# A change to a kernel

A Trainium2 kernel in Tile. Each change is traced through the code before it is run; then its result is given, and at the end why.

## The inputs

From the reference program:

~~~python
D_MODEL = 1024
BATCH = 1
SEQ = 512
DEPTH = 1
DEC_BATCH = 8
DEC_SEQ = 1
PAST_LEN = 2048
PAGE_SIZE = 128
N_HEADS = 16
HEAD_DIM = D_MODEL // N_HEADS
N_KV_HEADS = 4
GROUP = N_HEADS // N_KV_HEADS
KV_W = N_KV_HEADS * HEAD_DIM
D_CONV = D_MODEL
CONV_WIDTH = 31
D_FF = 4 * D_MODEL
CMP_STRIDE = 16
CMP_LEN = 2 * CMP_STRIDE
SLC_BLOCK = 64
SLC_RATIO = SLC_BLOCK // CMP_STRIDE
N_SEL = 16
WINDOW = 512
NSA_Q_BLOCK = 16
EPS = 1e-6
IN_SIZES = (2 * D_CONV, N_HEADS * HEAD_DIM) + (KV_W,) * 6 + (3 * N_HEADS, D_MODEL, D_MODEL)
IN_OFFSETS = tuple(int(v) for v in np.cumsum(IN_SIZES)[:-1])
D_IN = sum(IN_SIZES)
F32 = jnp.float32
kernel_name = "hybrid_conformer_nsa_decode_step"
~~~

The reference program's inputs, by name, type and shape:

~~~text
x_prompt: float32 [1, 512, 1024]
x_sample: float32 [8, 1, 1024]
cache_cmp_kv: float32 [1, 160, 128, 2, 4, 64]
cache_slc_kv: float32 [1, 160, 128, 2, 4, 64]
state_win_kv: float32 [1, 8, 512, 2, 4, 64]
state_conv: float32 [1, 8, 30, 1024]
page_table: int32 [8, 16]
ln1_g: float32 [1, 1024]
w_in: float32 [1, 1024, 6704]
cmp_pos: float32 [1, 32, 2, 64]
cmp_w: float32 [1, 32, 2]
cmp_w1: float32 [1, 2, 64, 64]
cmp_w2: float32 [1, 2, 64, 64]
conv_w: float32 [1, 31, 1024]
conv_b: float32 [1, 1024]
conv_ln_g: float32 [1, 1024]
conv_ln_b: float32 [1, 1024]
w_conv_pw: float32 [1, 1024, 1024]
w_out: float32 [1, 1024, 1024]
ln2_g: float32 [1, 1024]
w_up: float32 [1, 1024, 4096]
w_down: float32 [1, 4096, 1024]
lnf_g: float32 [1024]
~~~

## The kernel

This version passes the check below. Parts that the changes do not touch are left out, as marked.

~~~python
from contextlib import ExitStack, nullcontext
import numpy as np
import concourse.bass as bass
import concourse.tile as tile
from concourse import mybir
from concourse.bass import ds
from concourse._compat import with_exitstack
F32 = mybir.dt.float32
F32R = mybir.dt.float32r
I32 = mybir.dt.int32
AF = mybir.ActivationFunctionType
OP = mybir.AluOpType
AX = mybir.AxisListType
PSUM = bass.MemoryType.PSUM
P = 128
NP_ = 512
NB = 8
T = NP_ + NB
HT = T // 2
D = 1024
KD = D // P
NH = 16
NKV = 4
HD = 64
CW = 31
FF = 4096
EPS = 1e-6
FILL = 3000
KTS_B, SG_B, UY_B = 2, 4, 10
SC_D = (0, 1, 2, 3)
PS1 = {"psd": 2, "pss": 2, "pst": 3, "pso": 1}
PS2 = {"psd": 3, "psx": 3, "psy": 2}
PS3 = {"psd": 4, "pst": 4}
PP_B, DH_B, TQ_B, PT_B, BM_B = 2, 1, 1, 2, 1
SORDER = (8, 9, 0, 1, 2, 3, 4, 5, 6, 7)
RT_E = lambda nc: nc.gpsimd
PRI_C, PRI_S = 2000, 500
W_P, W_D, W_S, W_D2, W_C = 72, 60, 90, 24, 64
BIG = 1e30
FLOOR = 1e25
QS = -(HD ** -0.5)
C_U = 0
C_Q = 2048
C_KC, C_VC, C_KS, C_VS, C_KW, C_VW = (3072 + 256 * i for i in range(6))
C_NG = 4608
C_GC = 4656
C_GA = 5680
def shape_constants():
    f = np.float32
    c = {}
    c["ident"] = np.eye(P, dtype=f)
    p = np.arange(P)
    dist = p[:, None] + 384 - np.arange(512)[None, :]
    c["dbase"] = np.where(dist >= 0, dist, BIG).astype(f)
    t = (np.arange(4)[:, None] * P + p[None, :]).T
    dist = t[:, :, None] - (16 * np.arange(32) + 31)[None, None, :]
    c["dcmp"] = np.where(dist >= 0, dist, BIG).astype(f)
    slopes = np.power(f(2.0), (-8.0 * np.arange(1, NH + 1, dtype=f) / NH).astype(f)).astype(f)
    c["slope"] = np.broadcast_to(slopes, (P, NH)).copy()
    past = 2048
    m = np.arange(P)
    sm = slopes[m % NH][:, None, None]
    p_ = np.arange(P)[None, None, :]
# ... lines 64 to 74 left out
    c["scb"] = np.tile(scb, (4, 1)).astype(f)
# ... lines 76 to 85 left out
    c["iof"] = np.concatenate([(p % 8 * 4)[:, None] + np.arange(4)[None, :], p[:, None] // 8 == np.arange(16)[None, :]],
                              axis=1).astype(f)
    return c
@with_exitstack
def hybrid_layer(ctx: ExitStack, tc: tile.TileContext, I, C, O):
# ... lines 91 to 101 left out
    kv_tok = lambda a: a[0, 0].rearrange("(t p) j h d -> p t j h d", p=P)
    act, dve, pool, pe = nc.scalar, nc.vector, nc.gpsimd, nc.tensor
    def f32(ap):
        return ap.bitcast(F32)
    def area(name, bufs=1, side="left"):
        st = ExitStack()
        return st, st.enter_context(tc.tile_pool(name=name, bufs=bufs, side=side, reuse_waits="tile"))
    consts = ctx.enter_context(tc.tile_pool(name="consts", bufs=1))
    keep_s, keep = area("keep")
    wt_s, wts = area("wts", bufs=2)
# ... lines 112 to 114 left out
    PS = {}
    def phase(name, bufs):
        if PS:
            PS["st"].close()
        PS["st"] = ctx.enter_context(ExitStack())
        PS["p"] = PS["st"].enter_context(tc.tile_pool(name=name, bufs=1, space=PSUM, reuse_waits="tile"))
        PS["n"] = bufs
    def pstile(shape, name, tag):
        return PS["p"].tile(shape, F32, name=name, tag=tag, bufs=PS["n"][tag])
    def psd(name="psd"):
        return pstile([P, HT], name, "psd")
    def pss(shape, name="pss"):
        return pstile(shape, name, "pss")
    def pst(shape, name="pst"):
        return pstile(shape, name, "pst")
    def pso(shape, name="pso"):
        return pstile(shape, name, "pso")
    def psx(shape, name="psx"):
        return pstile(shape, name, "psx")
    def psy(shape, name="psy"):
        return pstile(shape, name, "psy")
    phase("ps1", PS1)
    def const(shape, name, dt=F32):
        return consts.tile(shape, dt, name=name)
    def hold(shape, name, dt=F32):
        return keep.tile(shape, dt, name=name)
    ini, init = area("init")
    def once(shape, name, dt=F32):
        return init.tile(shape, dt, name=name)
    def bcast(ap, n):
        return bass.AP(tensor=ap.tensor, offset=ap.offset, ap=[[0, P], [1, n]])
    def newton(r, v, tmp):
        dve.tensor_mul(tmp, r, r)
        dve.tensor_mul(tmp, tmp, v)
        dve.tensor_scalar(tmp, tmp, -0.5, 1.5, op0=OP.mult, op1=OP.add)
        dve.tensor_mul(r, r, tmp)
    xts = []
# ... lines 152 to 163 left out
    ones = const([P, P], "ones")
    pool.memset(ones, 1.0 / D)
    pti = once([P, NB, 16], "pti", I32)
    nc.scalar.dma_start(pti.rearrange("p b a -> p (b a)"), bcast(I["page_table"], 16 * NB))
# ... lines 168 to 172 left out
    vr = once([40, P], "vr")
    wc = const([P, 32, 2], "wc")
    wp = once([32, 2], "wp")
    pos2 = once([32, 2, 2, HD], "pos2")
    w1bd = const([P, 2, P], "w1bd")
    w2r = once([P, 2, P], "w2r")
    pool.memset(w1bd, 0.0)
    pool.memset(w2r, 0.0)
    w2bd = const([P, 2, P], "w2bd")
    cwr = once([CW, D], "cwr")
    slope = plp.tile([P, NH], F32, name="slope")
    dbase = plp.tile([P, 512], F32, name="dbase")
    dcmp = plp.tile([P, 4, 32], F32, name="dcmp")
# ... lines 186 to 190 left out
    def small_loads():
        nc.sync.dma_start(wc, bcast(I["cmp_w"], 64).rearrange("p (w j) -> p w j", j=2))
        nc.sync.dma_start(wp, I["cmp_w"][0])
        for r in range(2):
# ... lines 195 to 220 left out
    def gather(cache, b, q, g):
        pool.indirect_dma_start(out=g.rearrange("p r f -> p (r f)"), out_offset=None, in_=cache,
                                in_offset=bass.IndirectOffsetOnAxis(ap=gix[:, b, q:q + 1], axis=0))
# ... lines 224 to 227 left out
    def norm1():
        def stats(js):
# ... lines 230 to 241 left out
            newton(rs[:, 0, c], rs[:, 1, c], rs[:, 2, c])
        def scale(j):
            n = P if j < 4 else NB
            dve.scalar_tensor_tensor(xts[j][:n], xts[j][:n], rs[:n, 0, j:j + 1], g1b[:n], op0=OP.mult, op1=OP.mult)
        def turn(j):
            n = P if j < 4 else NB
            for kk in range(2):
                ps = pst([P, 4, P])
                for k in range(4):
                    c = (4 * kk + k) * P
                    pe.transpose(ps[:, k, :n], xts[j][:n, c:c + P], ident[:n, :n])
                oh = hH[:, 4 * kk:4 * kk + 4, P * j:P * j + n]
                act.copy(oh, ps[:, :, :n])
                last = dve.tensor_sub(hL[:, 4 * kk:4 * kk + 4, P * j:P * j + n], ps[:, :, :n], f32(oh))
            return last
        stats((0, 1, 2))
        scale(0)
        scale(1)
        turn(0)
        scale(2)
        turn(1)
        stats((3, 4))
        turn(2)
        scale(3)
        scale(4)
        turn(3)
        last = turn(4)
        dve.tensor_tensor(pta, pti, iof[:, None, 4:].to_broadcast([P, NB, 16]), op=OP.mult)
        dve.tensor_reduce(ptf, pta, axis=AX.X, op=OP.add)
        for b in range(NB):
            dve.scalar_tensor_tensor(gix[:, b], ptf[:, b:b + 1].to_broadcast([P, 4]), 32.0, iof[:, :4], op0=OP.mult, op1=OP.add)
        return last
    hH = hp.tile([P, KD, T], F32R, name="hH", tag="H")
    hL = hp.tile([P, KD, T], F32R, name="hL", tag="L")
    early = {}
    def wfetch(w, pieces, r0=0):
        raw = wts.tile([P, KD, P], F32, name="wraw")
        o = 0
        for c, n in pieces:
            nc.sync.dma_start(raw[:, :, o:o + n], w[r0:r0 + D, c:c + n].rearrange("(k p) c -> p k c", p=P))
            o += n
        return raw
    def wload(w, pieces, r0=0, low=pool):
        raw = early.pop(pieces[0][0], None) or wfetch(w, pieces, r0)
        o = sum(n for c, n in pieces)
        wh = wts.tile([P, KD, P], F32R, name="wh")
        wl = wts.tile([P, KD, P], F32R, name="wl")
        act.copy(wh[:, :, :o], raw[:, :, :o])
        low.tensor_tensor(wl[:, :, :o], raw[:, :, :o], f32(wh[:, :, :o]), op=OP.subtract)
        return wh, wl
    def dense(wh, wl, aH, aL, evac, n=P):
        for hf in range(2):
            ps = psd()
            c = HT * hf
            for k in range(KD):
                pe.matmul(ps[:n], wh[:, k, :n], aH[:, k, c:c + HT], start=(k == 0), stop=False)
                pe.matmul(ps[:n], wh[:, k, :n], aL[:, k, c:c + HT], start=False, stop=False)
                pe.matmul(ps[:n], wl[:, k, :n], aH[:, k, c:c + HT], start=False, stop=(k == KD - 1))
            evac(hf, c, ps)
    def pcols(hf):
        return (0, HT) if hf == 0 else (HT, NP_ - HT)
    Qz = hold([P, 2, NB, 32], "Qz")
    pool.memset(Qz, 0.0)
    KX = hold([P, 2, 16], "KX")
    news = hold([NB, 2, 512], "news")
    gtok = hold([P, 4, 48], "gtok")
    gs16 = hold([32, 3, NB], "gs16")
    gbh = hold([P, 2], "gbh")
    pool.memset(gbh, 0.0)
    ckD = plp.tile([P, NKV, 2, 32], F32R, name="ckD")
    VcD = plp.tile([32, NKV, P], F32R, name="VcD")
    compK = plp.tile([P, 2, NB, P], F32, name="compK")
# ... lines 314 to 318 left out
    def temp(name):
        return temps.tile([P, T], F32, name=name, tag="temp")
    def cmp_kv(ap):
        kvc = qk("kvc")
        kvs = ap.tile([P, 4, NB], F32, name="kvs")
        for f in range(4):
            wh, wl = wload(w_in, [((C_KC, C_VC)[f // 2] + P * (f % 2), P)])
            def ev(hf, c, ps):
                p0, n = pcols(hf)
                act.copy(kvc[:, f, p0:p0 + n], ps[:, :n])
                if hf == 1:
                    dve.tensor_copy(kvs[:, f], ps[:, n:])
            dense(wh, wl, hH, hL, ev)
            yield
        for t in range(5):
            n = P if t < 4 else NB
            ps = pst([P, 4, P])
            for f in range(4):
                pe.transpose(ps[:n, f, :], kvc[:, f, P * t:P * t + P] if t < 4 else kvs[:, f], ident)
            tok = temp("tok")[:, :NP_]
            act.copy(tok[:n], ps[:n].rearrange("p f c -> p (f c)"))
            if t < 4:
                nc.sync.dma_start(o_cmp_p[0, 0, P * t:P * t + P].rearrange("t j h d -> t (j h d)"), tok)
            else:
                nc.sync.dma_start(o_cmp_s[0, :, 0].rearrange("b j h d -> b (j h d)"), tok[:NB])
        yield
        pf = ap.tile([P, 2, 2, 2, 32], F32, name="pf")
        for j in range(2):
            for s in range(2):
                for h in range(2):
                    v = kvc[:, 2 * j + h, :NP_].rearrange("p (c w) -> p c w", w=16)
                    tmp = temp("ptmp")[:, :NP_].rearrange("p (c w) -> p c w", w=16)
                    dve.tensor_tensor(tmp, v, wc[:, 16 * s:16 * s + 16, j][:, None, :].to_broadcast([P, 32, 16]),
                                      op=OP.mult)
                    dve.tensor_reduce(pf[:, s, j, h], tmp, axis=AX.X, op=OP.add)
        for j in range(2):
            dve.tensor_scalar(pf[:, 0, j], pf[:, 0, j], pev[:, j:j + 1], None, op0=OP.add)
        a = pf[:, 0].rearrange("p j h c -> p (j h) c")
        b_ = pf[:, 1].rearrange("p j h c -> p (j h) c")
# ... lines 358 to 360 left out
        hid = ap.tile([P, 2, 64], F32, name="hidp")
        for j in range(2):
            pe.matmul(ps[:, j], w1bd[:, j], pf[:, 0, j].rearrange("p h c -> p (h c)"), start=True, stop=True)
        act.activation(hid, ps, AF.Tanh, scale=0.5)
        dve.scalar_tensor_tensor(hid, hid, 1.0, ps, op0=OP.add, op1=OP.mult)
        ps = pst([P, 2, 32])
        pe.matmul(ps.rearrange("p h c -> p (h c)"), w2bd[:, 0], hid[:, 0], start=True, stop=True)
        for s in range(2):
            for d in range(2):
                act.copy(ckD[64 * d:64 * d + 64, s:4:2, 0], ps[64 * s:64 * s + 64])
                dve.tensor_sub(ckD[64 * d:64 * d + 64, s:4:2, 1], ps[64 * s:64 * s + 64],
                               f32(ckD[64 * d:64 * d + 64, s:4:2, 0]))
        ps = pst([32, 2, P])
        for h in range(2):
            pe.matmul(ps[:, h], hid[:, 1, 32 * h:32 * h + 32], w2bd[:, 1], start=True, stop=True)
        pv = ps.rearrange("p h (s f) -> p (h s) f", s=2)
        act.copy(VcD[:, :, :HD], pv)
        dve.tensor_sub(VcD[:, :, HD:], pv, f32(VcD[:, :, :HD]))
        yield
    def ngates():
        wh, wl = wload(w_in, [(C_NG, 48)])
        ngT = temp("ngT")
        def ev(hf, c, ps):
            act.activation(ngT[:48, c:c + HT], ps[:48], AF.Tanh, scale=0.5)
        dense(wh, wl, hH, hL, ev, n=48)
        dve.tensor_scalar(ngT[:48], ngT[:48], 0.5, 0.5, op0=OP.mult, op1=OP.add)
        ps = pst([P, 4, 48])
        for t in range(4):
            pe.transpose(ps[:, t], ngT[:48, P * t:P * t + P], ident[:48, :48])
        act.copy(gtok, ps)
        for r in range(3):
            for d in range(2):
                nc.sync.dma_start(gs16[16 * d:16 * d + 16, r], ngT[16 * r:16 * r + 16, NP_:])
        for b in range(NB):
            nc.sync.dma_start(gbh[32 * (b % 4):32 * (b % 4) + 16, b // 4:b // 4 + 1], ngT[0:16, NP_ + b:NP_ + b + 1])
        yield
    QC, KV = {}, {}
    def project(g):
        t4 = qk("qkv")
        qc, kv = t4[:, :2], t4[:, 2:]
        kt, vtok = kv[:, 0], kv[:, 1, :NP_].rearrange("p (t r d) -> p t r d", t=4, r=2)
        half, s_ = divmod(g, 2)
        for t in range(2):
            wh, wl = wload(w_in, [(C_Q + 256 * g + P * t, P)])
            def ev(hf, c, ps):
                act.activation(qc[:, t, c:c + HT], ps, AF.Copy, scale=QS)
                if hf == 1:
                    for s in range(2):
                        act.copy(Qz[64 * s_:64 * s_ + 64, half, :, 4 * g + 2 * t + s], qc[64 * s:64 * s + 64, t, NP_:])
            dense(wh, wl, hH, hL, ev)
            yield
        for j in range(2):
            wh, wl = wload(w_in, [((C_KS, C_VS)[j] + 64 * g, 64), ((C_KW, C_VW)[j] + 64 * g, 64)])
            if j == 1:
                kt = temp("kt")
            dense(wh, wl, hH, hL, lambda hf, c, ps: act.copy(kt[:, c:c + HT], ps))
            if j == 0:
                dve.tensor_copy(KX[64 * s_:64 * s_ + 64, half, 0:8], kt[0:64, NP_:])
            yield
            ps = pst([P, 4, P])
            for t in range(4):
                pe.transpose(ps[:, t], kt[:, P * t:P * t + P], ident)
            tok = vtok if j == 1 else temp("tok")[:, :NP_].rearrange("p (t r d) -> p t r d", t=4, r=2)
            act.copy(tok.rearrange("p t r d -> p t (r d)"), ps)
            for r, o in enumerate((o_slc_p, o_win_p)):
                nc.sync.dma_start(kv_tok(o)[:, :, j, g], tok[:, :, r])
            ps = pst([NB, P])
            pe.transpose(ps, kt[:, NP_:], ident)
            for r in range(2):
                dve.tensor_copy(news[:, r, 256 * j + 64 * g:256 * j + 64 * g + 64], ps[:, 64 * r:64 * r + 64])
            if j == 1:
                QC[g], KV[g] = qc, kv
            yield
    def attend(g, ap):
        while g not in QC:
            yield
        rt = ap.tile([P, 8, NP_], F32R, name="rt")
        vt = ap.tile([P, 4, 2, P], F32R, name="vt")
        qc, kv = QC[g], KV[g]
        vtok = kv[:, 1, :NP_].rearrange("p (t r d) -> p t r d", t=4, r=2)
        for r in range(2):
            a = 64 * r
            act.copy(rt[a:a + 64, 4 + 2 * r], kv[a:a + 64, 0, :NP_])
            dve.tensor_sub(rt[a:a + 64, 5 + 2 * r], kv[a:a + 64, 0, :NP_], f32(rt[a:a + 64, 4 + 2 * r]))
        nc.sync.dma_start(f32(rt[64:128, 4:6]), f32(rt[0:64, 4:6]))
        nc.sync.dma_start(f32(rt[0:64, 6:8]), f32(rt[64:128, 6:8]))
        for hh in range(4):
            a, o = 64 * (hh % 2), 64 - 64 * (hh % 2)
            act.copy(rt[a:a + 64, hh], qc[a:a + 64, hh // 2, :NP_])
            RT_E(nc).tensor_tensor(rt[o:o + 64, hh], qc[a:a + 64, hh // 2, :NP_], f32(rt[a:a + 64, hh]), op=OP.subtract)
        act.copy(vt[:, :, :, :HD], vtok)
        RT_E(nc).tensor_tensor(vt[:, :, :, HD:], vtok, f32(vt[:, :, :, :HD]), op=OP.subtract)
        yield
        for hh in range(4):
            h = 4 * g + hh
            dh = ap.tile([P, 512], F32, name="dh", bufs=DH_B)
            dc = ap.tile([P, 4, 32], F32, name="dc", bufs=2)
            pool.tensor_scalar(dh, dbase, slope[:, h:h + 1], 1.0, op0=OP.mult, op1=OP.mult)
            pool.tensor_scalar(dc, dcmp, slope[:, h:h + 1], 1.0, op0=OP.mult, op1=OP.mult)
            po = pso([P, 512])
            for r in range(-1, 2):
                st = ap.tile([P, 3, 4], F32, name="st", bufs=4)
                mn, sm, rr = st[:, 0], st[:, 1], st[:, 2]
                if r < 0:
                    pc = ap.tile([P, 4, 32], F32, name="pc", bufs=2)
                    psc = pss([P, 4, 32])
                    ph = [pc[:, i] for i in range(4)]
                else:
                    pp = ap.tile([P, 1280], F32, name="pp", bufs=PP_B)
                    ph = [pp[:, 64 * i * (i + 1):64 * (i + 1) * (i + 2)] for i in range(4)]
                for i in range(4):
                    nk = P * (i + 1)
                    q = rt[:, hh, P * i:P * i + P]
                    if r >= 0 and i != 1:
                        pb = pss([P, 512])
                    ps = psc[:, i] if r < 0 else pb[:, P:P + nk] if i == 1 else pb[:, :nk]
                    for l in range(2):
                        k = ckD[:, g, l] if r < 0 else rt[:, 4 + 2 * r + l, :nk]
                        pe.matmul(ps, q, k, start=(l == 0), stop=(l == 1))
                    bias = dc[:, i] if r < 0 else dh[:, 384 - P * i:512]
                    dve.tensor_tensor_reduce(out=ph[i], in0=ps, in1=bias, scale=1.0, scalar=FLOOR, op0=OP.add, op1=OP.min,
                                             accum_out=mn[:, i:i + 1])
                    act.activation(ph[i], ph[i], AF.Exp, scale=-1.0, bias=mn[:, i:i + 1], accum_out=sm[:, i:i + 1])
                    if r >= 0:
                        yield
# ... lines 486 to 488 left out
                for i in range(4):
                    if i in SC_D:
                        dve.tensor_scalar(ph[i], ph[i], rr[:, i:i + 1], None, op0=OP.mult)
                    else:
                        pool.tensor_scalar(ph[i], ph[i], rr[:, i:i + 1], 1.0, op0=OP.mult, op1=OP.mult)
                for js in ((0,), (1,), (2, 3)) if r >= 0 else ((0,),):
                    n = P if r >= 0 else 32
                    ps = pst([P, 512])
                    off, o = {}, 0
                    for j in js:
                        off[j] = o
                        for i in range(j, 4):
                            pe.transpose(ps[:n, o:o + P], ph[i][:, P * j:P * j + n], ident)
                            o += P
                    pt = ap.tile([P, 2, 512], F32R, name="pt", bufs=PT_B)
                    act.copy(pt[:n, 0, :o], ps[:n, :o])
                    dve.tensor_sub(pt[:n, 1, :o], ps[:n, :o], f32(pt[:n, 0, :o]))
                    for j in js:
                        v = vt[:, j, r] if r >= 0 else VcD[:, g]
                        for l in range(2):
                            pe.matmul(po[:, P * j:], v, pt[:n, l, off[j]:off[j] + P * (4 - j)], start=(r < 0 and l == 0),
                                      stop=(r == 1 and j == 3 and l == 1), skip_group_check=True)
                    yield
            oc = ap.tile([P, NP_], F32, name="oc", bufs=2)
            a = 64 * (hh % 2)
            act.copy(oc[a:a + 64], po[64 - a:128 - a])
            dve.tensor_add(attnT[a:a + 64, 2 * g + hh // 2, :NP_], po[a:a + 64], oc[a:a + 64])
            yield
    def pool_cache(pp):
        for b in range(NB):
            pl = pp.tile([P, 4, P], F32, name="pl")
            for _ in range(1):
                acc = pp.tile([P, 2, 2, 256], F32, name="acc")
                for q in range(4):
                    g = pp.tile([P, 4, 512], F32, name="cg", bufs=2)
                    gather(cache_c, b, q, g)
                    for r in range(4):
                        for s in range(2):
                            for j in range(2):
                                w = 16 * s + 4 * q + r
                                x = g[:, r, 256 * j:256 * j + 256]
                                if q == 0 and r == 0:
                                    dve.tensor_scalar(acc[:, s, j], x, wc[:, w, j:j + 1], None, op0=OP.mult)
                                else:
                                    dve.scalar_tensor_tensor(acc[:, s, j], x, wc[:, w, j:j + 1], acc[:, s, j],
                                                             op0=OP.mult, op1=OP.add)
                    yield
                ps = pst([P, 4, P])
                for f in range(4):
                    pe.transpose(ps[:, f], acc[:, 0].rearrange("p j f -> p (j f)")[:, P * f:P * f + P], ident)
                for j in range(2):
                    act.activation(pl[:, 2 * j:2 * j + 2], ps[:, 2 * j:2 * j + 2], AF.Identity, bias=pev[:, j:j + 1])
                ps = pst([P, 4, P])
                for f in range(4):
                    pe.transpose(ps[:, f], acc[:, 1].rearrange("p j f -> p (j f)")[:, P * f:P * f + P], ident)
                dve.tensor_add(pl[:, :, :127], pl[:, :, :127], ps[:, :, 1:])
                yield
            for j in range(2):
                for h in range(2):
                    ps = pst([P, P])
                    pe.matmul(ps, w1bd[:, j], pl[:, 2 * j + h], start=True, stop=True)
                    hid = pp.tile([P, P], F32, name="hidc", bufs=2)
                    act.activation(hid, ps, AF.Tanh, scale=0.5)
                    dve.scalar_tensor_tensor(hid, hid, 1.0, ps, op0=OP.add, op1=OP.mult)
                    ps = pst([P, P])
                    if j == 0:
                        pe.matmul(ps, w2bd[:, 0], hid, start=True, stop=True)
                        act.copy(compK[:, h, b], ps)
                    else:
                        pe.matmul(ps, hid, w2bd[:, 1], start=True, stop=True)
                        act.copy(compV[:, b, P * h:P * h + P], ps)
                    yield
    def sample_cmp(bp):
        bt = lambda shape, name: bp.tile(shape, F32, name=name)
# ... lines 563 to 578 left out
        for u in range(2):
            dve.tensor_tensor_reduce(out=pc[:, u], in0=ps[:, u], in1=scb, scale=1.0, scalar=FLOOR, op0=OP.add, op1=OP.min,
                                     accum_out=sv[:, u, 0:1])
            act.activation(pc[:, u], pc[:, u], AF.Exp, scale=-1.0, bias=sv[:, u, 0:1], accum_out=sv[:, u, 1:2])
        dve.tensor_scalar(sv[:, :, 1:2], sv[:, :, 1:2], 1e-30, None, op0=OP.max)
        dve.reciprocal(sv[:, :, 2:3], sv[:, :, 1:2])
# ... lines 585 to 597 left out
        dve.tensor_add(sc[:, 0], sc[:, 0], at(6))
        dve.scalar_tensor_tensor(sc[:, 1], sc[:, 0], 2.0, at(3), op0=OP.mult, op1=OP.add)
        dve.tensor_add(sc[:, 1], sc[:, 1], at(7))
        a = sc[:, 1][:, None, :].to_broadcast([32, 30, 30])
# ... lines 602 to 605 left out
        dve.tensor_add(gt, gt, eq)
        dve.tensor_reduce(sc[:, 0], gt, axis=AX.X, op=OP.add)
        m32 = bt([32, 32], "m32")
        dve.memset(m32, 0.0)
        dve.tensor_scalar(m32[:, 1:31], sc[:, 0], 13.0, BIG, op0=OP.is_ge, op1=OP.mult)
        ps = psx([P, NB, 32])
        for b in range(NB):
            pe.matmul(ps[:, b], eb[:, b], m32, start=True, stop=True)
        dve.tensor_copy(msk, ps)
        nc.sync.dma_start(o_slc_s[0, :, 0].rearrange("b j h d -> b (j h d)"), news[:, 0])
        yield
    class Sample:
        def __init__(self, sp):
            self.sp = sp
            t = lambda sh, n: sp.tile(sh, F32, name=n)
            self.acc = t([P, NB + 2, 256], "sacc")
            self.st = t([P, 2, NB + 2], "sst")
            self.sn = t([32, 2, NB], "snew")
# ... lines 624 to 630 left out
        def first(self):
            ps = psx([P, 2, NB])
            for h in range(2):
                pe.transpose(ps[:, h], self.w0[:, P * h:P * h + P], ident[:NB, :NB])
            dve.tensor_copy(KX[:, :, 8:16], ps)
            ps = psx([32, NB, 2])
            for b in range(NB):
                for h in range(2):
                    pe.matmul(ps[:, b], Qz[:, h, b], KX[:, h, b:b + 9:8], start=(h == 0), stop=(h == 1))
            dve.tensor_copy(self.sn[:, 0], ps[:, :, 0])
            dve.tensor_scalar(self.sn[:, 1], ps[:, :, 1], self.sb_row, None, op0=OP.add)
            yield
        def cached(self, b, q):
            g = self.sp.tile([P, 4, 512], F32, name="sg", bufs=SG_B)
            gather(cache_s, b, q, g)
            return g
        def window(self, b):
            g = self.sp.tile([P, 4, 512], F32, name="sg", bufs=SG_B)
            sw = state_win.rearrange("b l f -> (b l) f")
            nc.sync.dma_start(g[:112], sw[512 * b + 1:512 * b + 449].rearrange("(p r) f -> p r f", r=4))
            nc.sync.dma_start(g[112:127], sw[512 * b + 449:512 * b + 509].rearrange("(p r) f -> p r f", r=4))
            nc.sync.dma_start(g[127:128, 0:3], sw[512 * b + 509:512 * b + 512].rearrange("(p r) f -> p r f", p=1))
            nc.sync.dma_start(g[127:128, 3], news[b:b + 1, 1])
            nc.sync.dma_start(o_win_s[0, b].rearrange("(p r) j h d -> p r (j h d)", r=4), g)
            return g
        def attend(self, col):
            sp, st = self.sp, self.st
            if col < NB:
                bias = sp.tile([P, 4, P], F32, name="bm", tag="bm", bufs=BM_B)
                pool.tensor_tensor(bias.rearrange("p r (n k) -> p r n k", n=32),
                                   self.sb_slc.rearrange("p r (n k) -> p r n k", n=32),
                                   msk[:, col][:, None, :, None].to_broadcast([P, 4, 32, 4]), op=OP.add)
            else:
                bias = self.sb_win
            gs = []
            pq = psy([P, 512])
            for i in range(4):
                b = col if col < NB else 4 * (col - NB) + i
                g = self.cached(b, i) if col < NB else self.window(b)
                gs.append(g)
                kt = []
                for h in range(2):
                    kt.append(sp.tile([P, 512], F32, name="kts", bufs=KTS_B))
                    ps = psx([P, 4, P])
                    for r in range(4):
                        pe.transpose(ps[:, r], g[:, r, P * h:P * h + P], ident)
                    act.copy(kt[h], ps.rearrange("p r k -> p (r k)"))
                for h in range(2):
                    pe.matmul(pq[32 * i:32 * i + 32], Qz[:, h, b], kt[h], start=(h == 0), stop=(h == 1))
                yield
            t = sp.tile([P, 512], F32, name="tq", bufs=TQ_B)
            dve.tensor_tensor_reduce(out=t, in0=pq, in1=bias.rearrange("p r k -> p (r k)"), scale=1.0, scalar=FLOOR,
                                     op0=OP.add, op1=OP.min, accum_out=st[:, 0, col:col + 1])
            act.activation(t, t, AF.Exp, scale=-1.0, bias=st[:, 0, col:col + 1], accum_out=st[:, 1, col:col + 1])
            ps = psx([P, 4, P])
            for r in range(4):
                pe.transpose(ps[:, r], t[:, P * r:P * r + P], ident)
            pt = sp.tile([P, 4, P], F32, name="spt", bufs=TQ_B)
            act.copy(pt, ps)
            yield
            po = psy([P, 256])
            for i in range(4):
                for r in range(4):
                    pe.matmul(po[32 * i:32 * i + 32], pt[:, r, 32 * i:32 * i + 32], gs[i][:, r, 256:], start=(r == 0),
                              stop=(r == 3))
                yield
            act.copy(self.acc[:, col], po)
            yield
        def finish(self):
            st, sn = self.st, self.sn
            t = lambda sh, n: self.sp.tile(sh, F32, name=n)
# ... lines 702 to 732 left out
            rN = self.sp.tile([NB, 2, NB, NH], F32, name="rN", tag="bm", bufs=BM_B)
# ... lines 734 to 765 left out
    U, Y = {}, {}
    cdone = []
    def uytile(name):
        return uy.tile([P, 552], F32, name=name, tag="uy", bufs=UY_B)
    def u_proj():
        for k in range(KD):
            ah = temp("ah")
            wh, wl = wload(w_in, [(C_U + P * k, P)])
            dense(wh, wl, hH, hL, lambda hf, c, ps: act.activation(ah[:, c:c + HT], ps, AF.Copy, scale=0.5))
            yield
            wh, wl = wload(w_in, [(C_U + D + P * k, P)])
            tb = temp("tb")
            u = uytile("u")
            pool.memset(u[:, :30], 0.0)
            def ev(hf, c, ps):
                act.activation(tb[:, c:c + HT], ps, AF.Tanh, scale=0.5)
                dve.scalar_tensor_tensor(u[:, 30 + c:30 + c + HT], tb[:, c:c + HT], 1.0, ah[:, c:c + HT], op0=OP.add,
                                         op1=OP.mult)
            dense(wh, wl, hH, hL, ev)
            act.copy(uT30[:, k], u[:, 512:550])
            U[k] = u
            yield
    def conv_taps(ks, share, tp=None):
        for k in ks:
            while k not in U:
                yield
            u = U[k]
            y = Y[k] = uytile("y")
            yk = y[:, :NP_]
            if share:
                act.activation(yk, u[:, 0:NP_], AF.Identity, scale=cwT[:, k, 0:1], bias=cbv[:, k:k + 1])
            else:
                dve.tensor_scalar(yk, u[:, 0:NP_], cwT[:, k, 0:1], cbv[:, k:k + 1], op0=OP.mult, op1=OP.add)
            for w in range(1, CW):
                if share:
                    tm = tp.tile([P, NP_], F32, name="ctm", bufs=2)
                    act.activation(tm, u[:, w:w + NP_], AF.Copy, scale=cwT[:, k, w:w + 1])
                    pool.tensor_tensor(yk, yk, tm, op=OP.add)
                else:
                    dve.scalar_tensor_tensor(yk, u[:, w:w + NP_], cwT[:, k, w:w + 1], yk, op0=OP.mult, op1=OP.add)
                if w % 4 == 0:
                    yield
            cdone.append(k)
    def conv_sample(bp):
        stT = bp.tile([P, KD, NB, 30], F32, name="stT")
        for a in range(2):
            sr = bp.tile([120, D], F32, name="sr")
            nc.sync.dma_start(sr, state_conv[4 * a:4 * a + 4].rearrange("b w c -> (b w) c"))
            for kk in range(2):
                ps = psx([P, 4, 120])
                for k in range(4):
                    c = P * (4 * kk + k)
                    pe.transpose(ps[:, k], sr[:, c:c + P], ident[:120, :120])
                last = act.copy(stT[:, 4 * kk:4 * kk + 4, 4 * a:4 * a + 4], ps.rearrange("p k (b w) -> p k b w", b=4))
        with tc.issue_after(last.ins):
            nc.scalar.dma_start(o_conv_s[0, :, 0:29], state_conv[:, 1:30])
        yield
        for k in range(KD):
            pool.tensor_tensor(stT[:, k], stT[:, k], cwT[:, k, None, 0:30].to_broadcast([P, NB, 30]), op=OP.mult)
        ys = bp.tile([P, 2, KD, NB], F32, name="ys")
        for k in range(KD):
            dve.tensor_reduce(ys[:, 0, k], stT[:, k], axis=AX.X, op=OP.add)
        dve.tensor_tensor(ys[:, 1], uT30[:, :, 30:38], cwT[:, :, 30:31].to_broadcast([P, KD, NB]), op=OP.mult)
        dve.tensor_add(ys[:, 0], ys[:, 0], ys[:, 1])
        for k in range(KD):
            dve.tensor_scalar(Y[k][:, NP_:T], ys[:, 0, k], cbv[:, k:k + 1], None, op0=OP.add)
        ct = bp.tile([38, D], F32, name="ct")
        for kk in range(2):
            ps = psx([38, 4, P])
            for k in range(4):
                pe.transpose(ps[:, k], uT30[:, 4 * kk + k], ident)
            act.copy(ct[:, 512 * kk:512 * kk + 512], ps.rearrange("p k c -> p (k c)"))
        nc.sync.dma_start(o_conv_p[0, 0], ct[:30])
        nc.sync.dma_start(o_conv_s[0, :, 29], ct[30:38])
        yield
    def colmean(src, eps, out, psum_tile):
        acc = temp("cacc")
        prev = src(0)
        for k in range(1, KD):
            dve.tensor_add(acc, prev, src(k))
            prev = acc
        for hf in range(2):
            ps = psum_tile([P, HT])
            pe.matmul(ps, ones, acc[:, HT * hf:HT * hf + HT], start=True, stop=True)
            dve.tensor_scalar(out[:, HT * hf:HT * hf + HT], ps, eps, None, op0=OP.add)
    def square(src, name):
        t = temp(name)
        act.activation(t, src, AF.Square)
        return t
    def conv_norm(cH, cL):
        mean = temp("mean")
# ... lines 857 to 868 left out
        for k in range(KD):
            dve.tensor_mul(Y[k][:, :T], Y[k][:, :T], rv)
            th = temp("th")
            v = temp("vv")
            act.activation(v, Y[k][:, :T], AF.Identity, scale=half_ln[:, k:k + 1], bias=half_ln[:, 8 + k:9 + k])
            act.activation(th, v, AF.Tanh)
            dve.scalar_tensor_tensor(v, th, 1.0, v, op0=OP.add, op1=OP.mult)
            act.copy(cH[:, k], v)
            dve.tensor_sub(cL[:, k], v, f32(cH[:, k]))
            yield
    def gate_attn():
        for k in range(KD):
            wh, wl = wload(w_in, [(C_GA + P * k, P)])
            ga = temp("ga")
            def ev(hf, c, ps):
                act.activation(ga[:, c:c + HT], ps, AF.Tanh, scale=0.5)
                p0, n = pcols(hf)
                a = attnT[:, k, p0:p0 + n]
                dve.scalar_tensor_tensor(a, ga[:, p0:p0 + n], 1.0, a, op0=OP.add, op1=OP.mult)
            dense(wh, wl, hH, hL, ev)
            dve.tensor_scalar(sA[:, k], ga[:, NP_:], 1.0, None, op0=OP.add)
            yield
    def gate_conv():
        for k in range(KD):
            wh, wl = wload(w_in, [(C_GC + P * k, P)])
            gc = GC[k] = gcp.tile([P, T], F32, name="gc", bufs=KD)
            dense(wh, wl, hH, hL, lambda hf, c, ps: act.activation(gc[:, c:c + HT], ps, AF.Tanh, scale=0.5))
            yield
    def merge(cH, cL, mH, mL):
        for k in range(KD):
            gc = GC[k]
            wh, wl = wload(w_pw, [(P * k, P)])
            def ev(hf, c, ps):
                g = gc[:, c:c + HT]
                dve.scalar_tensor_tensor(g, g, 1.0, ps, op0=OP.add, op1=OP.mult)
                dve.tensor_add(g, attnT[:, k, c:c + HT], g)
                act.activation(mH[:, k, c:c + HT], g, AF.Copy, scale=0.5)
                dve.scalar_tensor_tensor(mL[:, k, c:c + HT], g, 0.5, f32(mH[:, k, c:c + HT]), op0=OP.mult, op1=OP.subtract)
            dense(wh, wl, cH, cL, ev)
            yield
    def run(*gens):
        gens = [[g, n, 0.0] for g, n in gens]
        while gens:
            e = min(gens, key=lambda e: (e[2] + 0.5) / e[1])
            try:
                next(e[0])
                e[2] += 1
            except StopIteration:
                gens.remove(e)
    def seq(*gens):
        for g in gens:
            yield from g
    def urgent(g, n):
        while True:
            h = tc.high_priority(offset=n) if n else nullcontext()
            with h:
                try:
                    next(g)
                except StopIteration:
                    return
            yield
    class low_priority:
        def __enter__(self):
            self.g = tc.high_priority(offset=-FILL)
            self.g.__enter__()
        def __exit__(self, *a):
            self.g.__exit__(*a)
    def filler(g):
        while True:
            with low_priority():
                try:
                    next(g)
                except StopIteration:
                    return
            yield
    for c in (C_KC, C_KC + P):
        early[c] = wfetch(w_in, [(c, P)])
    with tc.manual_schedule():
        last = norm1()
    small_loads()
    small_prep()
    ini.close()
    def after_start(g):
        while True:
            with tc.issue_after(last.ins):
                try:
                    next(g)
                except StopIteration:
                    return
            yield
    qk_s, qkp = area("qkp")
    def qk(name):
        return qkp.tile([P, 4, T], F32, name=name, tag="qk", bufs=2)
    pa, ap = area("ap")
    pl2_s, plp2 = area("plp2", side="right")
    def project_all():
        yield from cmp_kv(plp2)
        yield from ngates()
        for g in range(NKV):
            yield from project(g)
    run((seq(*[attend(g, ap) for g in range(NKV)]), 4 * (1 + 4 * 15)), (project_all(), W_D),
        (after_start(pool_cache(plp2)), W_P))
    pl2_s.close()
    pa.close()
    qk_s.close()
    phase("ps2", PS2)
    uy_s, uy = area("uy")
    gc_s, gcp = area("gcp")
    sA = gcp.tile([P, KD, NB], F32, name="sA")
    GC = {}
    cc = []
    def sample_stage():
        cs, cp_ = area("cmpp", side="right")
        yield from urgent(sample_cmp(cp_), PRI_C)
        cs.close()
        plp_s.close()
        ss_, sp = area("sp", side="right")
        S = Sample(sp)
        yield from urgent(S.first(), PRI_C)
        for col in SORDER:
            yield from urgent(S.attend(col), PRI_S)
        yield from urgent(S.finish(), PRI_S)
        ss_.close()
    run((sample_stage(), W_S), (seq(u_proj(), gate_attn()), W_D2), (conv_taps(tuple(range(KD)), False), W_C))
    cs, cp_ = area("cvs", side="right")
    run((conv_sample(cp_), 1))
    cs.close()
    xs_, x1p = area("x1", side="right")
    x1 = x1p.tile([P, KD, T], F32, name="x1")
    c2s, c2 = area("c2", side="right")
    cH = c2.tile([P, KD, T], F32R, name="cH")
    cL = c2.tile([P, KD, T], F32R, name="cL")
    dve.tensor_mul(attnT[:, :, NP_:], attnT[:, :, NP_:], sA)
    run((conv_norm(cH, cL), 12))
    run((gate_conv(), 8))
    phase("ps3", PS3)
    gs, gp = area("gp", side="right")
    for j in range(5):
        n = P if j < 4 else NB
        xt = gp.tile([P, D], F32, name="xr", tag="p4", bufs=2)
        nc.sync.dma_start(xt[:n], xp[P * j:P * j + P] if j < 4 else xs)
        for kk in range(2):
            ps = pst([P, 4, P])
            for k in range(4):
                c = (4 * kk + k) * P
                pe.transpose(ps[:, k, :n], xt[:n, c:c + P], ident[:n, :n])
            act.copy(x1[:, 4 * kk:4 * kk + 4, P * j:P * j + n], ps[:, :, :n])
    gs.close()
    mH = hp.tile([P, KD, T], F32R, name="mH", tag="H")
    mL = hp.tile([P, KD, T], F32R, name="mL", tag="L")
    run((merge(cH, cL, mH, mL), 1))
    c2s.close()
    gc_s.close()
    uy_s.close()
    xg_s, xgp = area("xg", side="right")
    xgH = xgp.tile([P, KD, T], F32R, name="xgH")
    xgL = xgp.tile([P, KD, T], F32R, name="xgL")
    for k in range(KD):
        wh, wl = wload(w_out, [(P * k, P)])
        def ev(hf, c, ps):
            dve.tensor_add(x1[:, k, c:c + HT], x1[:, k, c:c + HT], ps)
        dense(wh, wl, mH, mL, ev)
        act.activation(xgH[:, k], x1[:, k], AF.Copy, scale=g2v[:, k:k + 1])
        dve.scalar_tensor_tensor(xgL[:, k], x1[:, k], g2v[:, k:k + 1], f32(xgH[:, k]), op0=OP.mult, op1=OP.subtract)
    r2 = temp("r2")
    colmean(lambda k: square(x1[:, k], "xsq"), EPS, r2, pst)
    dve.reciprocal(r2, r2)
    fa = hp.tile([P, KD, T], F32, name="fa", tag="H")
    as_, apool = area("at")
    aT = {}
    def up(hc):
        a = aT[hc] = apool.tile([P, 2, 4, T], F32R, name="aT", bufs=3)
        for k in range(4):
            wh, wl = wload(w_up, [(512 * hc + P * k, P)], low=dve)
            def ev(hf, c, ps):
                rl = temp("rl")
                act.activation(rl[:, :HT], ps, AF.Relu)
                act.activation(a[:, 0, k, c:c + HT], rl[:, :HT], AF.Square)
                dve.tensor_mul(rl[:, :HT], rl[:, :HT], rl[:, :HT])
                dve.tensor_sub(a[:, 1, k, c:c + HT], rl[:, :HT], f32(a[:, 0, k, c:c + HT]))
            dense(wh, wl, xgH, xgL, ev)
    def down(q):
        a0, a1 = aT[2 * q], aT[2 * q + 1]
        class cat:
            def __init__(self, l):
                self.l = l
            def __getitem__(self, ix):
                p, k, c = ix
                return (a0, a1)[k // 4][p, self.l, k % 4, c]
        for k in range(KD):
            wh, wl = wload(w_down, [(P * k, P)], r0=D * q, low=dve)
            def ev(hf, c, ps):
                a = fa[:, k, c:c + HT]
                if q == 0:
                    act.copy(a, ps)
                else:
                    dve.tensor_add(a, a, ps)
                if q == 3:
                    dve.tensor_mul(a, a, r2[:, c:c + HT])
                    dve.tensor_add(a, a, x1[:, k, c:c + HT])
# ... lines 1069 to 1079 left out
    gfb = ep.tile([P, D], F32, name="gfb")
    nc.sync.dma_start(gfb, bass.AP(tensor=I["lnf_g"].tensor, offset=I["lnf_g"].offset, ap=[[0, P], [1, D]]))
    for j in range(5):
        n = P if j < 4 else NB
        yt = ep.tile([P, D], F32, name="yt", bufs=3)
        sv = ep.tile([P, 4], F32, name="fsv", bufs=2)
# ... lines 1086 to 1090 left out
        sq = ep.tile([P, D], F32, name="sqf")
        act.activation(sq[:n], yt[:n], AF.Square, accum_out=sv[:n, 0:1])
        dve.tensor_scalar(sv[:n, 1:2], sv[:n, 0:1], 1.0 / D, EPS, op0=OP.mult, op1=OP.add)
        act.activation(sv[:n, 2:3], sv[:n, 1:2], AF.Sqrt)
        dve.reciprocal(sv[:n, 3:4], sv[:n, 2:3])
        newton(sv[:n, 3:4], sv[:n, 1:2], sv[:n, 2:3])
        dve.scalar_tensor_tensor(yt[:n], yt[:n], sv[:n, 3:4], gfb[:n], op0=OP.mult, op1=OP.mult)
        nc.sync.dma_start(o_yp[0, P * j:P * j + P] if j < 4 else o_ys.rearrange("b s d -> (b s) d"), yt[:n])
    for st in (es, hp_s, tm_s, wt_s, keep_s, xg_s, xs_, PS["st"]):
        st.close()
_INS = ["x_prompt", "x_sample", "cache_cmp_kv", "cache_slc_kv", "state_win_kv", "state_conv", "page_table", "ln1_g", "w_in",
        "cmp_pos", "cmp_w", "cmp_w1", "cmp_w2", "conv_w", "conv_b", "conv_ln_g", "conv_ln_b", "w_conv_pw", "w_out",
        "ln2_g", "w_up", "w_down", "lnf_g"]
_OUTS = [(1, 512, 1024), (8, 1, 1024), (1, 1, 512, 2, 4, 64), (1, 8, 1, 2, 4, 64), (1, 1, 512, 2, 4, 64),
         (1, 8, 1, 2, 4, 64), (1, 1, 512, 2, 4, 64), (1, 8, 512, 2, 4, 64), (1, 1, 30, 1024), (1, 8, 30, 1024)]
def kernel(**inputs):
    import concourse.bacc as bacc
    from concourse.bass_utils import run_bass_kernel_spmd
    nc = bacc.Bacc("TRN2", target_bir_lowering=False, num_devices=1)
    arrays, I, C, O = {}, {}, {}, []
    for name in _INS:
        a = np.ascontiguousarray(inputs[name])
        arrays[f"in_{name}_dram"] = a
        I[name] = nc.dram_tensor(f"in_{name}_dram", a.shape, mybir.dt.from_np(a.dtype), kind="ExternalInput").ap()
    for name, a in shape_constants().items():
        arrays[f"c_{name}_dram"] = a
        C[name] = nc.dram_tensor(f"c_{name}_dram", a.shape, F32, kind="ExternalInput").ap()
    for i, shape in enumerate(_OUTS):
        O.append(nc.dram_tensor(f"out_{i}_dram", shape, F32, kind="ExternalOutput").ap())
    with tile.TileContext(nc) as tc:
        hybrid_layer(tc, I, C, O)
    r = run_bass_kernel_spmd(nc, [arrays], core_ids=[0])
    return tuple(r.results[0][f"out_{i}_dram"] for i in range(len(_OUTS)))
~~~

## The check

Each version is built for the chip and then run in the instruction-level simulator with its race detector on. The run must end, and the outputs must be finite and agree with the reference within bounds. A version can fail by a data race, a semaphore race, a deadlock, NaN or inf, wrong values, a read of memory that it has not written, or a refusal by the build. The simulator fills memory that was never written with NaN and refuses most reads of bytes that still belong to an earlier tile. Tile gives a tile its slot at its first write; tiles of one tag take their slots in the order in which the code first writes them, while other ready work may be reordered; a deadlock over slots is found when the kernel is built.

## Change 1, to the kernel above

~~~diff
--- before.py
+++ after.py
@@ -33,6 +33,9 @@
 PS3 = {"psd": 4, "pst": 4}
 PP_B, DH_B, TQ_B, PT_B, BM_B = 2, 1, 1, 2, 1
 SORDER = (8, 9, 0, 1, 2, 3, 4, 5, 6, 7)
+POOL_B, PTM_B, QK_B = (0, 2, 4, 6), 2, 1
+CONV_D = (0, 2, 3, 5, 6)
+CONV_S = (1, 4, 7)
 RT_E = lambda nc: nc.gpsimd
 PRI_C, PRI_S = 2000, 500
 W_P, W_D, W_S, W_D2, W_C = 72, 60, 90, 24, 64
@@ -395,7 +398,10 @@
             nc.sync.dma_start(gbh[32 * (b % 4):32 * (b % 4) + 16, b // 4:b // 4 + 1], ngT[0:16, NP_ + b:NP_ + b + 1])
         yield
     QC, KV = {}, {}
+    built = set()
     def project(g):
+        while g > 0 and g - 1 not in built:
+            yield
         t4 = qk("qkv")
         qc, kv = t4[:, :2], t4[:, 2:]
         kt, vtok = kv[:, 0], kv[:, 1, :NP_].rearrange("p (t r d) -> p t r d", t=4, r=2)
@@ -450,6 +456,7 @@
             RT_E(nc).tensor_tensor(rt[o:o + 64, hh], qc[a:a + 64, hh // 2, :NP_], f32(rt[a:a + 64, hh]), op=OP.subtract)
         act.copy(vt[:, :, :, :HD], vtok)
         RT_E(nc).tensor_tensor(vt[:, :, :, HD:], vtok, f32(vt[:, :, :, :HD]), op=OP.subtract)
+        built.add(g)
         yield
         for hh in range(4):
             h = 4 * g + hh
@@ -524,14 +531,21 @@
                     gather(cache_c, b, q, g)
                     for r in range(4):
                         for s in range(2):
+                            w = 16 * s + 4 * q + r
+                            share = s == 1 and b in POOL_B
+                            if share:
+                                tm = acc[:, 1] if q == 0 and r == 0 else pp.tile([P, 2, 256], F32, name="ptm", bufs=PTM_B)
                             for j in range(2):
-                                w = 16 * s + 4 * q + r
                                 x = g[:, r, 256 * j:256 * j + 256]
-                                if q == 0 and r == 0:
+                                if share:
+                                    act.activation(tm[:, j], x, AF.Copy, scale=wc[:, w, j:j + 1])
+                                elif q == 0 and r == 0:
                                     dve.tensor_scalar(acc[:, s, j], x, wc[:, w, j:j + 1], None, op0=OP.mult)
                                 else:
                                     dve.scalar_tensor_tensor(acc[:, s, j], x, wc[:, w, j:j + 1], acc[:, s, j],
                                                              op0=OP.mult, op1=OP.add)
+                            if share and (q or r):
+                                pool.tensor_tensor(acc[:, 1], acc[:, 1], tm, op=OP.add)
                     yield
                 ps = pst([P, 4, P])
                 for f in range(4):
@@ -927,6 +941,17 @@
                 except StopIteration:
                     return
             yield
+    def alternate(a, n, b, m):
+        live = [(a, n), (b, m)]
+        while live:
+            for e in list(live):
+                for _ in range(e[1]):
+                    try:
+                        next(e[0])
+                    except StopIteration:
+                        live.remove(e)
+                        break
+                    yield
     class low_priority:
         def __enter__(self):
             self.g = tc.high_priority(offset=-FILL)
@@ -958,7 +983,7 @@
             yield
     qk_s, qkp = area("qkp")
     def qk(name):
-        return qkp.tile([P, 4, T], F32, name=name, tag="qk", bufs=2)
+        return qkp.tile([P, 4, T], F32, name=name, tag="qk", bufs=QK_B)
     pa, ap = area("ap")
     pl2_s, plp2 = area("plp2", side="right")
     def project_all():
@@ -989,7 +1014,8 @@
             yield from urgent(S.attend(col), PRI_S)
         yield from urgent(S.finish(), PRI_S)
         ss_.close()
-    run((sample_stage(), W_S), (seq(u_proj(), gate_attn()), W_D2), (conv_taps(tuple(range(KD)), False), W_C))
+    run((sample_stage(), W_S), (alternate(u_proj(), 2, gate_attn(), 1), W_D2), (conv_taps(CONV_D, False), 8 * len(CONV_D)),
+        (conv_taps(CONV_S, True, gcp), 8 * len(CONV_S)))
     cs, cp_ = area("cvs", side="right")
     run((conv_sample(cp_), 1))
     cs.close()
~~~

### Trace

1. Hunks in order.
 - Constants: `POOL_B`, `PTM_B`=2, `QK_B`=1, `CONV_D`, `CONV_S`.
 - `project`: a spin on the new set `built`. `attend`: `built.add(g)` after the split copies.
 - `pool_cache`: for s=1 and b in (0,2,4,6), products go to ACT into `ptm` [P,2,256] (or `acc[:, 1]`) and the sum to Pool.
 - `alternate`: a new interleaver.
 - `qk`: tag "qk" goes from 2 slots to 1.
 - Phase 2 `run`: u_proj and gate_attn alternate 2:1. The taps are split into a DVE list and an ACT/Pool list, the second with tile `ctm` [P,512], bufs 2, in `gcp`.

2. Tag "qk" with one slot. First user: `kvc` in `cmp_kv`. Its last printed reads are the transposes and the `dve.tensor_tensor(tmp, v, ...)` products, all traced before `project(0)` creates `t4`. So t4(0) waits on readers already in the code.
 t4(1): who reads t4(0) last? `attend(0)` reads `qc` and `kv` in `act.copy(rt[...])`, the two subtracts, and `vt`; `built.add(g)` stands after all of them. The output DMA reads `vtok` inside project(0). The `news` copy reads `ps`, and KX and Qz copies come inside project as well. After `built.add`, attend uses `rt`, `vt`, `ckD`, `VcD` and none of `qc`, `kv`, `vtok`. So no read of t4(0) is traced after the first write of t4(1).

3. Can the spins lock each other at trace time? project(1) yields until 0 is in `built`; attend(0) yields until 0 is in `QC`, which project(0) sets with no wait. Middle trip: attend(1) starts when attend(0) ends, finds `QC[1]` or yields; project(1) needs only built 0, so it finishes. project(2) needs built 1, which attend(1) adds on its first step. Last: attend(3) needs project(3), which needs built 2, already added. In `run`, every yield raises `e[2]`, so the min moves on to other generators. No loop without progress.
 On slots: project(1)'s evacuation may hold a `psd` slot while awaiting "qk". The readers it awaits in attend(0) use ACT, DVE and Pool and no PSUM tile; `rt` and `vt` of g=0 are free. For g=1, `rt` awaits attend(0)'s matmuls, which need pss, pst, pso and not psd. No cycle.

4. `pool_cache`, b=0, q=0, r=0: s=0 runs `dve.tensor_scalar` into `acc[:, 0, j]`. s=1: w=16, `tm = acc[:, 1]`, ACT writes `tm[:, 0]` and `tm[:, 1]`; `q or r` is 0, so no add. This initialises all 512 columns of `acc[:, 1]`. r=1: w=17, tm is a fresh ptm, ACT fills both j, Pool adds [P,2,256] to [P,2,256]. Middle, q=2, r=1: w=16+8+1=25, as before. Last, q=3, r=3: w=31, then the transposes read `acc[:, 1]`. b=1: share is False, and the DVE path is the old one. `w` is now computed before j and does not depend on it.
 Are the operands legal? ACT takes a [P,1] scale, as the Trainium skill's ScalarE page states; x is fp32 SBUF. Pool touches SBUF only. The printed `act.activation(xgH[:, k], ..., AF.Copy, scale=g2v...)` has the same form. Each ptm is fully written before its add.

5. Ordering of the new ACT to Pool traffic. acc and ptm are tiles with tracked accesses, so each cross-engine pair receives a wait. Two successive Pool adds on `acc[:, 1]` are tracked accesses to one tile too, so Tile orders them as well. The gathers share the Pool queue: gather(b,q+2) needs cg readers done, including ACT products; those need a ptm slot, freed by Pool adds that precede that gather in the code. Closed, since the ready order of the code is itself a valid order.

6. `alternate`: trip 1 takes two steps of u_proj (ah for k=0, then tb and u), then one of gate_attn. Ninth trip: u_proj has 16 steps, so its 17th `next` raises, the tuple is removed and `break` goes to gate_attn, if live. gate_attn takes 8 steps in 8 trips and its 9th raises. `list(live)` guards the removal; the `yield` stands outside the `try`. `ah` lives over one yield only, and no `ga` falls between.
 Does early gate_attn clash with the sample stage over `attnT`? gate_attn writes columns `pcols`: 0..259 and 260..511. Sample columns are gated later by `dve.tensor_mul(attnT[:, :, NP_:], ..., sA)`, after the run. The prompt columns were final in phase 1. The hidden part of `finish` is not guessed at; gate_attn stays off the sample columns.

7. Tag "uy", 10 slots. Live tiles at a point in the code = u made but not tapped out + Y made. With n made, d done, and at most two in progress, that is (n−d)+(d+2)=n+2, at most 10. Worst: u0..u7 made, y0 and y1 running: 8+2=10, equal to `UY_B`. Next y2 comes only after one u has had its last tap (`w`=30, in the step after the yield at w=28), so a slot opens. Releasing u0 needs y0 and u0 only, and releasing u1 needs y1, ctm, ACT and Pool. No deadlock at exactly 10.

8. Tap split: CONV_D (0,2,3,5,6) plus CONV_S (1,4,7) covers 0..7 once, so `conv_sample` finds every `Y[k]`. Share path, k=1: ACT `Identity` writes yk from `cwT[:, k, 0:1]` and bias `cbv`; w=1..30: ACT into ctm, Pool adds. u reads end at column 30+511=541, within 30+520 written by memset and both evacuations. For w=1..30 the arithmetic is the same sum in fp32, product rounded and then added. `cdone` order changes; no printed line reads it.

9. Space. Phase 1: qk falls by 8320 bytes, ptm adds 4096: net smaller. Phase 2: ctm adds 4096. The total cannot be formed because declarations are left out. A comparison: phase 1 before had 16640 (qk) + about 47300 (ap) + at least 13824 (plp) + about 25000 (plp2), near 102.8 KB over the shared areas. Phase 2 after has 22080 + 20992 + about 57344 (sp), near 100.4 KB plus small and hidden `finish` tiles. This suggests room, though hidden tiles leave some doubt.

10. Weighing. No race, uninitialised read or cycle emerged. The riskiest new access is t4(g+1) overwriting the single qk slot, closed by `while g > 0 and g - 1 not in built`; next is the exact fit of ten uy slots, closed by step 7. The residual risk is SBUF space in phase 2. The forecast is that the version passes.

Verdict before the run: it passes the check (chance of passing: 87 in 100).

### Result

The version passed the check.

## Why change 1 passed

A near version deadlocked:

~~~text
DeadlockException: Deadlock detected!
Tile rt_2921 (needed by I-2929, InstTensorCopy from kernel.py::452) is waiting for a slot of tag 'rt' (without tag= or offset=, a tile's tag is its name) of pool 'ap' (bufs=1); all of that tag's slots are held by rt_1237.
Tile qkv_1953 (needed by I-1985, InstActivation from kernel.py::409) is waiting for a slot of tag 'qk' of pool 'qkp' (bufs=1); all of that tag's slots are held by qkv_1315.
Tile vt_2922 (needed by I-2937, InstTensorCopy from kernel.py::454) is waiting for a slot of tag 'vt' (without tag= or offset=, a tile's tag is its name) of pool 'ap' (bufs=1); all of that tag's slots are held by vt_1238.
[cut]
~~~

From that version to this one:

~~~diff
--- before.py
+++ after.py
@@ -399,5 +399,8 @@
         yield
     QC, KV = {}, {}
+    built = set()
     def project(g):
+        while g > 0 and g - 1 not in built:
+            yield
         t4 = qk("qkv")
         qc, kv = t4[:, :2], t4[:, 2:]
@@ -454,4 +457,5 @@
         act.copy(vt[:, :, :, :HD], vtok)
         RT_E(nc).tensor_tensor(vt[:, :, :, HD:], vtok, f32(vt[:, :, :, :HD]), op=OP.subtract)
+        built.add(g)
         yield
         for hh in range(4):
~~~

Change 1 leaves tag "qk" one slot, so the next `t4` can be written only when every reader of the last one has run. Those readers include `act.copy(rt[...])`, the subtracts and the `vt` copies in `attend`. The line that keeps this sound is `while g > 0 and g - 1 not in built`, with `built.add(g)` placed after those reads. `project(2)` is therefore traced after `attend(1)` has built `rt` and `vt`, which is itself traced after all of `attend(0)`. The waits for "qk", `rt` and `vt` then point back to earlier code.

Without those lines the message shows `qkv_1953` waiting for `qkv_1315`, while `rt_2921` and `vt_2922` wait for `rt_1237` and `vt_1238`. By the numbers, the later `qkv` was traced long before the `rt` and `vt` whose copies likely have to free `qkv_1315`. `rt_1237` is freed only when its head group's matmuls end. Those likely stood behind PSUM tiles of the blocked `project`: it and `attend` share tag "pst", and tiles of one tag are first written in code order, a rule given with the check. The message is cut, so this last link is not shown. In the kernel before change 1, `bufs=2` on "qk" gave the projection a second slot.

The trace in hindsight. Steps 2 and 3 decided it: each reader of the old `t4` precedes `built.add(g)`, and the trace-time spins cannot lock. Step 3 looked for a cycle mainly through `psd` and did not follow tag "pst", which `project` and `attend` share; the near version's cycle likely ran through it. Step 9 rested partly on a guess: the printed `sp` tiles come to 53392 bytes, and its "about 57344" needs left-out ones. The pass settles the doubt about phase 2 space, the exact fit of ten "uy" slots for the schedule that was built, and the left-out part of `finish` beside the early `gate_attn`. It settles nothing about the chip.

To carry over. When a tag shared by interleaved generators is cut to one slot, check that every reader of the old tile is traced before the first write of the next, and follow every other tag, PSUM included, that both generators use.
